# A change to a kernel

A Trainium2 kernel in Tile for eight cores. Each change is traced through the code before it is run; then its result is given, and at the end why.

## The inputs

From the reference program:

~~~python
D_MODEL = 2048
BATCH = 1
SEQ = 256
DEPTH = 1
MEM_LEN = 256
EPS = 1e-6
GLA_HEADS = 4
GLA_DK = D_MODEL // (4 * GLA_HEADS)
GLA_DV = D_MODEL // (2 * GLA_HEADS)
GLA_GATE_RANK = 16
GLA_TAU = 16.0
GLA_CHUNK = 64
SG_GROUPS = 4
SG_DIM = D_MODEL // (2 * SG_GROUPS)
SG_CHUNK = 128
XA_HEADS = 4
XA_DIM = D_MODEL // (2 * XA_HEADS)
BRANCH_W = D_MODEL // 2
N_BRANCH = 3
D_FF = 256 * ((8 * D_MODEL // 3 + 255) // 256)
IN_SPLITS = (GLA_HEADS * GLA_DK,
             GLA_HEADS * GLA_DK,
             GLA_HEADS * GLA_DV,
             GLA_HEADS * GLA_DV,
             GLA_GATE_RANK,
             SG_GROUPS * SG_DIM,
             SG_GROUPS * SG_DIM,
             XA_HEADS * XA_DIM,
             N_BRANCH * D_MODEL)
IN_WIDTH = 12304
kernel_name = "hybrid_gla_gmlp_memxattn_macaron"
_first_inputs = setup_float32
_narrow_inputs = setup_float32
~~~

The reference program's inputs, by name, type and shape, before any split over the cores:

~~~text
x: bfloat16 [1, 256, 2048]
mem: bfloat16 [1, 256, 2048]
ffn1_norm: bfloat16 [1, 2048]
ffn1_w_gate: bfloat16 [1, 2048, 5632]
ffn1_w_up: bfloat16 [1, 2048, 5632]
ffn1_w_down: bfloat16 [1, 5632, 2048]
mix_norm: bfloat16 [1, 2048]
mem_norm: bfloat16 [1, 2048]
w_in: bfloat16 [1, 2048, 12304]
gla_w_gate_up: bfloat16 [1, 16, 512]
gla_gate_bias: bfloat16 [1, 512]
gla_out_norm: bfloat16 [1, 4, 256]
sg_ln_g: bfloat16 [1, 4, 256]
sg_ln_b: bfloat16 [1, 4, 256]
sg_w_s: bfloat16 [1, 4, 128, 128]
sg_b_s: bfloat16 [1, 4, 128]
w_kv_mem: bfloat16 [1, 2048, 2048]
w_branch: bfloat16 [1, 3, 1024, 2048]
w_out: bfloat16 [1, 2048, 2048]
ffn2_norm: bfloat16 [1, 2048]
ffn2_w_gate: bfloat16 [1, 2048, 5632]
ffn2_w_up: bfloat16 [1, 2048, 5632]
ffn2_w_down: bfloat16 [1, 5632, 2048]
final_norm: bfloat16 [2048]
~~~

## The kernel

This version passes the check below. Parts that the changes do not touch are left out, as marked.

~~~python
import numpy as np
import concourse.bass as bass
from concourse import mybir
ALL = ("core_a", "core_b", "hbm")
HEAD = ("core_a", "core_b")
def input_shard_spec():
    return {
        "ffn1_w_gate": (None, None, ALL),
        "ffn1_w_up": (None, None, ALL),
        "ffn1_w_down": (None, ALL, None),
        "ffn2_w_gate": (None, None, ALL),
        "ffn2_w_up": (None, None, ALL),
        "ffn2_w_down": (None, ALL, None),
        "mix_norm": (None, ALL),
        "ffn2_norm": (None, ALL),
        "w_branch": (None, None, None, ALL),
        "w_out": (None, None, ALL),
        "gla_w_gate_up": (None, None, HEAD),
        "gla_gate_bias": (None, HEAD),
        "gla_out_norm": (None, HEAD, "hbm"),
        "sg_ln_g": (None, HEAD, None),
        "sg_ln_b": (None, HEAD, None),
# ... lines 23 to 25 left out
BF = mybir.dt.bfloat16
F32 = mybir.dt.float32
OP = mybir.AluOpType
AF = mybir.ActivationFunctionType
AX = mybir.AxisListType
G8 = [list(range(8))]
EPS = 1e-6
I32 = mybir.dt.int32
KO = [0, 2, 4, 6, 8, 10, 12, 14, 1, 3, 5, 7, 9, 11, 13, 15]
def kernel(tc, ins, outs):
    nc = tc.nc
    V, S, T, P, Y = nc.vector, nc.scalar, nc.tensor, nc.gpsimd, nc.sync
    out = outs[0][0]
    pid = nc.partition_id()
    head = pid // 2
    half = pid % 2
    with (
        tc.sbuf_pool(name="cst", bufs=1) as cst,
        tc.sbuf_pool(name="wts", bufs=1) as wts,
        tc.sbuf_pool(name="act", bufs=1) as act,
        tc.sbuf_pool(name="tmp", bufs=2) as tmp,
        tc.psum_pool(name="ps", bufs=6) as ps,
        tc.psum_pool(name="pt", bufs=2) as pt,
    ):
        nstream = [0]
        def acc():
            return ps.tile([128, 512], F32, name="acc", tag="acc")
        def tp(shape, dt):
            return pt.tile(shape, dt, name="tp", tag="tp")
        def xchg(kind, dst, src, pat, **kw):
            nstream[0] += 1
            with tc.collective(replica_groups=G8, shared_outs=[dst], sems=1, stream=f"x{nstream[0]}") as cc:
                (r,) = cc.sems
                inc = cc.remote_dma_broadcast_einops(dst, src, remote_sem=r, **{kind: pat}, **kw)
                cc.wait_inc(r, inc, acquire=[dst])
        chain = []
        L = {}
        held = {}
        depth = [8]
        def after(d, other):
            tc.add_manual_dep(d.ins, other.ins.name, mybir.DependencyInfo(mybir.DependencyClass.Sync, mybir.DependencyReason.DATA), reason="pace")
        def load(dst, src):
            d = Y.dma_start(out=dst, in_=src)
            if len(chain) >= depth[0]:
                after(d, chain[-depth[0]])
            chain.append(d)
            return d
        def small(dst, src):
            return P.dma_start(out=dst, in_=src)
# ... lines 75 to 85 left out
        ident = cst.tile([128, 128], BF, name="ident")
        load(ident[:], ident_d[:])
        xsb = act.tile([128, 2, 2048], BF, name="xs", tag="s4")
        xs = [xsb[:, i, :] for i in range(2)]
        def load_x(j):
            for i in range(2):
                load(xs[i][:, 1024 * j:1024 * j + 1024], ins["x"][0, 128 * i:128 * i + 128, 1024 * j:1024 * j + 1024])
        load_x(0)
        vr1 = cst.tile([16, 128], BF, name="vr1")
        S.dma_start(out=vr1[:], in_=ins["ffn1_norm"][0].rearrange("(r c) -> r c", c=128))
        identf = cst.tile([128, 128], F32, name="identf")
        V.tensor_copy(identf[:], ident[:])
        vr = cst.tile([48, 128], BF, name="vr")
        V.memset(vr[:], 0.0)
        small(vr[16:32, :], ins["mem_norm"][0].rearrange("(r c) -> r c", c=128))
        small(vr[32:34, :], ins["mix_norm"][0].rearrange("(r c) -> r c", c=128))
        small(vr[34:36, :], ins["ffn2_norm"][0].rearrange("(r c) -> r c", c=128))
        small(vr[36:37, :], ins["gla_gate_bias"][0].rearrange("(r c) -> r c", c=128))
        small(vr[37:38, :], ins["gla_out_norm"][0])
        small(vr[38:39, :], ins["sg_b_s"][0])
        pack = cst.tile([128, 256], F32, name="pack")
        mask = pack[:, 0:128]
        blk = pack[:, 128:256]
        ones = cst.tile([128, 128], BF, name="ones")
        V.memset(ones[:], 1.0)
        onesf = cst.tile([128, 128], F32, name="onesf")
        V.memset(onesf[:], 1.0)
        scan1 = cst.tile([128, 256], F32, name="scan1")
        V.memset(scan1[:], 1.0)
        pwm = acc()
        for _ in range(6):
            T.matmul(pwm[:], ones[:], scan1[:].bitcast(BF), start=True, stop=True)
        vec = cst.tile([128, 48], F32, name="vec")
        vecb = cst.tile([128, 48], BF, name="vecb")
        def wtile(shape, name, off):
            return wts.tile(shape, BF, name=name, offset=off)
        def load_gu(n, groups, step, also=lambda k0: None):
            sg = ins[f"ffn{n}_w_gate"][0].rearrange("(k p) f -> p k f", p=128)
            su = ins[f"ffn{n}_w_up"][0].rearrange("(k p) f -> p k f", p=128)
            ks, k0 = [], 0
            for g in groups:
                w = wtile([128, g, 1408], f"wgu{n}_{k0}", 2816 * k0)
                a = KO[k0] if step == 2 else k0
                sl = slice(a, a + step * (g - 1) + 1, step)
                d = load(w[:, :, 0:704], sg[:, sl, :])
                L[f"gu{n}_{k0}b"] = load(w[:, :, 704:1408], su[:, sl, :])
                L[f"gu{n}_{k0}"] = d
                ks += [w[:, j, :] for j in range(g)]
                k0 += g
                also(k0)
            return ks
        def load_d(n):
            src = ins[f"ffn{n}_w_down"][0]
            wd = []
            for j in range(5):
                w = wtile([128, 2048], f"wd{n}_{j}", 45056 + 4096 * j)
                load(w[:], src[128 * j:128 * j + 128, :])
                wd.append(w)
            w0 = wtile([128, 1024], f"wd{n}_5", 45056 + 4096 * 5)
            for u in range(2):
                (Y.dma_start if u == 0 else load)(w0[64 * u:64 * u + 64, :], src[640:704, 1024 * u:1024 * u + 1024])
            return wd, w0
        def rstd_of(dst, *parts):
            n = dst.shape[-1]
            vh = tmp.tile([128, 4], F32, name="nvh")[:, 0:n]
            yi = tmp.tile([128, 4], I32, name="nyi")[:, 0:n]
            y = tmp.tile([128, 4], F32, name="ny")[:, 0:n]
            w = tmp.tile([128, 4], F32, name="nw")[:, 0:n]
# ... lines 154 to 169 left out
        def diag(rc):
            dg = tmp.tile([128, 256], F32, name="dg", tag="sg")
            for i in range(2):
                V.tensor_scalar(dg[:, 128 * i:128 * i + 128], identf[:], rc[:, i:i + 1], None, op0=OP.mult)
            return dg
        def gain_T(src, dst, gcol, i, j, parts):
            def tr(p, c, n):
                for m in range(n):
                    a = 8 * j + c + m
                    T.transpose(p[:, m, :], src[i][:, 128 * a:128 * a + 128], ident[:])
# ... lines 180 to 182 left out
            for c, n, e, big in parts:
                if big == "share":
                    p = whole[:, c:c + n, :]
                else:
                    t = ps.tile([128, n, 128], BF, name="acc", tag="acc") if big else tp([128, n, 128], BF)
# ... lines 188 to 193 left out
                else:
                    for m in range(n):
                        S.activation(o[:, m, :], p[:, m, :], AF.Copy, scale=vec[:, gcol + a + m:gcol + a + m + 1])
        def tok_ss(src, name):
            ss = act.tile([128, 2], F32, name=f"ss_{name}")
            junk = act.tile([128, 2048], BF, name="junk", tag="mga0")
            for i in range(2):
                S.activation(junk[:], src[i][:], AF.Square, accum_out=ss[:, i:i + 1])
            return ss
        def tok_rstd(ss, name):
            rc = act.tile([128, 2], F32, name=f"rc_{name}")
            rstd_of(rc[:], (ss[:], 1.0 / 2048, EPS))
            return rc, diag(rc)
        def tok_bc(dg, name, tag="rbx"):
            p = tp([128, 256], F32)
            T.matmul(p[:], onesf[:], dg[:], start=True, stop=True)
            rb = act.tile([128, 256], F32, name=f"rb_{name}", tag=tag)
            S.copy(rb[:], p[:])
            return rb
        def ffn(wg, wd, wd0, ks, rhs, rb, rc2, hook, lead=0):
            banks = [acc() for _ in range(6)]
            def dst(m):
                return banks[m // 2][:, 256 * (m % 2):256 * (m % 2) + 256]
            def mm(i, m, t=None):
                o = 640 if m == 10 else 128 * (m // 2) + 768 * (m % 2)
                d, b = (dst(m), rhs(ks[i])) if t is None else (dst(m)[:, 128 * t:128 * t + 128], rhs(ks[i], t))
                T.matmul(d, wg[i][:, o:o + 128], b, start=(i == 0 and m % 2 == 0 and t != 1), stop=(i == 15 and (m % 2 == 1 or m == 10)), skip_group_check=True)
# ... lines 221 to 243 left out
            hT = act.tile([128, 5, 256], BF, name="hT", tag="hT")
            h0 = act.tile([128, 256], BF, name="h0", tag="h0")
            sg0 = act.tile([64, 256], F32, name="sg0", tag="sg0")
            rbv = None
            for m in (5, 0, 1, 2, 3, 4):
# ... lines 249 to 254 left out
                sg = sg0 if m == 5 else tmp.tile([128, 256], F32, name="sg", tag="sg")
                V.tensor_tensor(sg[0:pr, :], banks[m][0:pr, 0:256], rbv[0:pr, :], op=OP.mult)
                S.activation(sg[0:pr, :], sg[0:pr, :], AF.Silu)
                if m == 5:
                    continue
                lo = banks[m - 1][64:128, 256:512] if m else banks[5][64:128, 0:256]
                V.tensor_tensor(hT[0:64, m, :], sg[0:64, :], lo, op=OP.mult)
                V.tensor_tensor(hT[64:128, m, :], sg[64:128, :], banks[m][0:64, 256:512], op=OP.mult)
            for u in range(2):
                V.tensor_tensor(h0[64 * u:64 * u + 64, :], sg0[:], banks[4][64:128, 256:512], op=OP.mult)
            hook("h", 0)
            for hf in range(2):
                part = act.tile([128, 2048], BF, name=f"part{hf}", tag=f"part{hf}")
                tl = slice(128 * hf, 128 * hf + 128)
                cols = [(512 * n, 512) for n in range(4)]
                if hf and lead:
                    cols[3:] = [(1536, 256), (1792, 256)]
                N = len(cols)
                pd = [acc() for _ in range(N)]
                five = [(n, 5) for n in (0, 2, 1, 3, 4)[0:N]]
                if hf:
# ... lines 276 to 282 left out
                for x, (n, k) in enumerate(seq):
                    lo, w = cols[n]
                    if k == 5:
                        u = lo // 1024
                        T.matmul(pd[n][:, 0:w], h0[64 * u:64 * u + 64, tl], wd0[64 * u:64 * u + 64, lo - 1024 * u:lo - 1024 * u + w], start=(first[n] == 5), stop=(end[n] == 5))
                    else:
                        T.matmul(pd[n][:, 0:w], hT[:, k, tl], wd[k][:, lo:lo + w], start=(first[n] == k), stop=(end[n] == k))
                    if k == end[n]:
                        o = part[:, lo:lo + w]
                        sc = rc2[:, hf:hf + 1]
                        if n % 2:
                            last = S.activation(o, pd[n][:, 0:w], AF.Copy, scale=sc)
                        else:
                            last = V.tensor_scalar(o, pd[n][:, 0:w], sc, None, op0=OP.mult)
                        held["part"] = part
                        hook(f"d{hf}", n)
                    hook(f"s{hf}", x)
                yield part, last
        with tc.manual_schedule(engines={mybir.EngineType.PE, mybir.EngineType.SP, mybir.EngineType.DVE, mybir.EngineType.Activation}):
            ms = [act.tile([128, 2048], BF, name=f"ms{i}", tag=f"ms{i}") for i in range(2)]
            pair = cst.tile([8, 128], F32, name="pair")
            def also(k0):
                if k0 == 6:
                    load_x(1)
                if k0 == 8:
                    load(pack[:], pack_d[:])
                    Y.dma_start(out=pair[:], in_=pair_d[bass.ds(head, 1), :, :].rearrange("a r p -> (a r) p"))
            wg1 = load_gu(1, [1, 1, 2, 2, 2, 2, 2, 2, 2], 1, also)
            depth[0] = 3
            wd1, wd01 = load_d(1)
            for i in range(2):
                load(ms[i][:], ins["mem"][0, 128 * i:128 * i + 128, :])
            xo = act.tile([128, 2, 256], BF, name="xo")
            Y.dma_start(out=xo[:], in_=ins["x"][0].rearrange("(i p) f -> p i f", p=128)[:, :, bass.ds(pid * 256, 256)])
            gu = cst.tile([16, 128], BF, name="gu")
            small(gu[:], ins["gla_w_gate_up"][0])
            lng1 = cst.tile([1, 2, 256], BF, name="lng1")
            small(lng1[:, 0, :], ins["sg_ln_g"][0])
            small(lng1[:, 1, :], ins["sg_ln_b"][0])
            ws = cst.tile([128, 128], BF, name="ws")
            small(ws[:], ins["sg_w_s"][0, 0])
            fg8 = cst.tile([8, 256], BF, name="fg8")
            small(fg8[:], ins["final_norm"].rearrange("(b f) -> b f", b=8))
            sel8 = cst.tile([8, 128], F32, name="sel8")
            small(sel8[:], sel8_d[:])
            win = ins["w_in"][0].rearrange("(k p) f -> p k f", p=128)
            wkv_s = ins["w_kv_mem"][0].rearrange("(k p) f -> p k f", p=128)
            wkv = wtile([128, 16, 384], "wkv", 15872)
            for j in range(2):
                load(wkv[:, 8 * j:8 * j + 8, 0:256], wkv_s[:, 8 * j:8 * j + 8, bass.ds(head * 256, 256)])
            for j in range(2):
                load(wkv[:, 8 * j:8 * j + 8, 256:384], wkv_s[:, 8 * j:8 * j + 8, bass.ds(pid * 128 + 1024, 128)])
            wk = wtile([128, 16, 128], "wk", 0)
            wv = wtile([128, 16, 144], "wv", 8192)
            wr = wtile([128, 16, 128], "wr", 28160)
            def load_h(dst, off, name):
                for j in range(2):
                    d = load(dst[:, 8 * j:8 * j + 8, :], win[:, 8 * j:8 * j + 8, bass.ds(off, 128)])
                    L[f"{name}{j}"] = d
            load_h(wv[:, :, 0:128], pid * 128 + 1024, "wv")
            load(wv[:, :, 128:144], win[:, :, 3072:3088])
            load_h(wk, head * 128 + half * 512, "wk")
            wxq = wtile([128, 16, 256], "wxq", 33792)
            for j in range(2):
                d = load(wxq[:, 8 * j:8 * j + 8, :], win[:, 8 * j:8 * j + 8, bass.ds(head * 256 + 5136, 256)])
                L[f"wxq{j}"] = d
            load_h(wr, pid * 128 + 2048, "wr")
            wsg = wtile([128, 16, 512], "wsg", 69632)
            for j in range(2):
                L[f"wsg{j}"] = load(wsg[:, 8 * j:8 * j + 8, 0:256], win[:, 8 * j:8 * j + 8, bass.ds(head * 256 + 3088, 256)])
                load(wsg[:, 8 * j:8 * j + 8, 256:512], win[:, 8 * j:8 * j + 8, bass.ds(head * 256 + 4112, 256)])
            wga = wtile([128, 16, 768], "wga", 45056)
            for i in (2, 1, 0):
                for j in range(2):
                    L[f"wga{i}{j}"] = load(wga[:, 8 * j:8 * j + 8, 256 * i:256 * i + 256], win[:, 8 * j:8 * j + 8, bass.ds(pid * 256 + (6160 + 2048 * i), 256)])
            wb = wtile([128, 24, 256], "wb", 16896)
            wbs = ins["w_branch"][0].rearrange("b (k p) f -> p b k f", p=128)
            for i in (2, 0, 1):
                L[f"wb{i}"] = load(wb[:, 8 * i:8 * i + 8, :], wbs[:, i])
            wo = wtile([128, 16, 256], "wo", 33792)
            wos = ins["w_out"][0].rearrange("(k p) f -> p k f", p=128)
            for j in range(2):
                L[f"wo{j}"] = load(wo[:, 8 * j:8 * j + 8, :], wos[:, 8 * j:8 * j + 8, :])
            wg2 = load_gu(2, [2] * 8, 1)
            wd2, wd02 = load_d(2)
            xT = act.tile([128, 16, 256], BF, name="xT", tag="s8c")
            pv = tp([128, 16], BF)
            T.transpose(pv[:], vr1[:], ident[0:16, 0:16])
            V.tensor_copy(vecb[:, 0:16], pv[:])
            V.tensor_copy(vec[:, 0:16], pv[:])
            for c, e, big in ((0, "V", False), (4, "S", True)):
                for i in range(2):
                    gain_T(xs, xT, 0, i, 0, [(c, 4, e, big)])
            ssx = act.tile([128, 2, 2], F32, name="ssx")
            rcxh = act.tile([128, 2], F32, name="rcxh")
            def x_ss(j):
                junk = act.tile([128, 2048], BF, name="junk", tag="mga0")
                for i in range(2):
                    S.activation(junk[:, 0:1024], xs[i][:, 1024 * j:1024 * j + 1024], AF.Square, accum_out=ssx[:, j, i:i + 1])
            def x_rest(i):
                if i == 0:
                    x_ss(1)
                gain_T(xs, xT, 0, i, 1, [(0, 5, "V", False), (5, 3, "S", False)])
            def x_norm():
                ss = act.tile([128, 2], F32, name="ss_x")
                V.tensor_tensor(ss[:], ssx[:, 0, :], ssx[:, 1, :], op=OP.add)
                rcx, held["dgx"] = tok_rstd(ss, "x")
                V.tensor_scalar(rcxh[:], rcx[:], 0.5, None, op0=OP.mult)
            x_ss(0)
            wsT = cst.tile([128, 128], BF, name="wsT")
            bsh = cst.tile([128, 1], F32, name="bsh")
            ngb = cst.tile([128, 1], F32, name="ngb")
            lngb = cst.tile([128, 2, 256], F32, name="lngb")
            fgb = cst.tile([128, 256], F32, name="fgb")
            def setup(n):
                if n == 0:
                    pv = tp([128, 48], BF)
                    T.transpose(pv[:], vr[:], ident[0:48, 0:48])
                    V.tensor_copy(vec[:, 16:48], pv[:, 16:48])
                    V.tensor_copy(vecb[:, 16:48], pv[:, 16:48])
                if n == 1:
                    pw = tp([128, 128], BF)
                    T.transpose(pw[:], ws[:], ident[:])
                    V.scalar_tensor_tensor(wsT[:], pw[:], 0.5, mask, op0=OP.mult, op1=OP.mult)
                    V.tensor_scalar(bsh[:], vec[:, 38:39], 0.5, None, op0=OP.mult)
                    V.tensor_scalar(ngb[:], vec[:, 36:37], -1.0, None, op0=OP.mult)
                if n == 2:
                    pl = tp([128, 512], F32)
                    T.matmul(pl[:], ones[0:1, :], lng1[:].rearrange("a b c -> a (b c)"), start=True, stop=True)
                    S.copy(lngb[:].rearrange("p a b -> p (a b)"), pl[:])
            def setup_final():
                sel8b = cst.tile([8, 128], BF, name="sel8b")
                V.tensor_copy(sel8b[:], sel8[:])
                pf = tp([128, 256], F32)
                T.matmul(pf[:], sel8b[:], fg8[:], start=True, stop=True)
                S.copy(fgb[:], pf[:])
            def hook1(w, i):
                if w == "k" and 5 <= i <= 6:
# ... lines 421 to 425 left out
                if (w, i) == ("h", 0):
                    held["m"] = tok_ss(ms, "m")
                if (w, i) == ("s1", 22):
                    held["m"] = tok_rstd(held["m"], "m")
                if (w, i) == ("s0", 23):
                    held["mT"] = act.tile([128, 16, 256], BF, name="mT", tag="s8c")
                at = (("s0", 23), ("s1", 4), ("s1", 9), ("s1", 18))
                if (w, i) in at:
                    j = at.index((w, i))
                    gain_T(ms, held["mT"], 16, j // 2, j % 2, [(0, 5, "V", "share"), (5, 3, "S", "share")])
            rsb = []
            for hf, (part, last) in enumerate(ffn(wg1, wd1, wd01, list(range(16)), lambda k: xT[:, k, :], lambda: tok_bc(held["dgx"], "x"), rcxh, hook1)):
                rb_ = act.tile([128, 8, 256], BF, name=f"rs{hf}", tag=f"rs{hf}")
                xchg("rearrange", rb_[:], part[:].rearrange("p (s f) -> p s f", s=8), "R P S F -> S P R F")
                rsb.append(rb_)
            after(L["wk0"], last)
            mT = held["mT"]
            rcm, dgm = held["m"]
            px1 = [acc() for _ in range(2)]
            def fold(hf, c):
                d = px1[c][:, 128 * hf:128 * hf + 128]
                T.matmul(d, xo[:, hf, 128 * c:128 * c + 128], ident[:], start=True, stop=False)
                for r in range(8):
                    T.matmul(d, rsb[hf][:, r, 128 * c:128 * c + 128], ident[:], start=False, stop=(r == 7))
            def gather_x():
                return act.tile([128, 2, 8, 256], BF, name="ag_x", tag="s4")
            def send_x(g, n, hg):
                xchg("repeat", g[:, n], hg[:], "R p f -> S p R f")
            def sumsq(parts, name):
                p = tp([128, 256], F32)
                for lo, n, tiles in parts:
                    for c in range(2):
                        T.matmul(p[:, lo:lo + n], ones[:], tiles[c], start=(c == 0), stop=(c == 1))
                row = act.tile([1, 256], F32, name=f"row_{name}", tag="row")
                held["row"] = S.copy(row[:], p[0:1, :])
                rows = act.tile([8, 256], F32, name=f"rows_{name}", tag="rows")
                xchg("repeat", rows[:], row[:], "R p f -> S (R p) f")
                return rows
            def rstd_cols(rows, name):
                pc = tp([128, 2], F32)
                for i in range(2):
                    T.matmul(pc[:, i:i + 1], rows[:, 128 * i:128 * i + 128], onesf[0:8, 0:1], start=True, stop=True)
                rc = act.tile([128, 2], F32, name=f"rc_{name}")
                rstd_of(rc[:], (pc[:], 1.0 / 2048, EPS))
                return rc, diag(rc)
            fold(0, 0)
            fold(0, 1)
            kTm = act.tile([128, 2, 256], BF, name="kTm")
            kTl = act.tile([128, 2, 256], BF, name="kTl")
            pks = []
            def mem_k(c):
                pk = acc()[:, 0:256]
                for k in range(16):
                    T.matmul(pk, wkv[:, k, 128 * c:128 * c + 128], mT[:, k, :], start=(k == 0), stop=(k == 15))
                pks.append(pk)
            mem_k(0)
            rbm = tok_bc(dgm, "m", "rb_o")
            x1 = act.tile([128, 2, 256], F32, name="x1")
            x1g = act.tile([128, 2, 256], F32, name="x1g")
            xgb = gather_x()
            xg = [xgb[:, c] for c in range(2)]
            sqs = []
            for c in range(2):
                fold(1, c)
                hg = act.tile([128, 256], BF, name=f"hg{c}", tag=f"hg{c}")
                held["hg"] = V.tensor_scalar(hg[:], px1[c][:, 0:256], vec[:, 32 + c:33 + c], None, op0=OP.mult)
                send_x(xgb, c, hg)
                sq = tmp.tile([128, 256], BF, name="sq", tag="sqb")
                S.activation(sq[:], px1[c][:, 0:256], AF.Square)
                sqs.append(sq[:])
                S.copy(x1[:, c, :], px1[c][:, 0:256])
                V.tensor_scalar(x1g[:, c, :], x1[:, c, :], vec[:, 34 + c:35 + c], None, op0=OP.mult)
            mem_k(1)
            rows1 = sumsq([(0, 256, sqs)], "x1")
            after(L["wk1"], held["row"])
            for c in range(2):
                kf = tmp.tile([128, 256], F32, name="kf", tag="sg")
                V.tensor_tensor(kf[:], pks[c], rbm[:], op=OP.mult)
                V.tensor_copy(kTm[:, c, :], kf[:])
                V.tensor_tensor(kTl[:, c, :], kf[:], kTm[:, c, :], op=OP.subtract)
            vms = act.tile([128, 2, 128], BF, name="vms")
            for i in range(2):
                pvm = acc()[:, 0:128]
                for k in range(16):
                    T.matmul(pvm, mT[:, k, 128 * i:128 * i + 128], wkv[:, k, 256:384], start=(k == 0), stop=(k == 15))
                S.activation(vms[:, i, :], pvm, AF.Copy, scale=rcm[:, i:i + 1])
            vma = act.tile([128, 8, 256], BF, name="vma", tag="mga1")
            xchg("repeat", vma[:], vms[:].rearrange("p m c -> p (m c)"), "R p f -> S p R f")
            def hx(k):
                return xg[k % 2][:, k // 2, :]
            pvg = acc()
            for i in range(2):
                for n, k in enumerate(KO):
                    if i == 1 and n == 6:
                        rc1, dg1 = rstd_cols(rows1, "x1")
                    T.matmul(pvg[:, 256 * i:256 * i + 144], hx(k)[:, 128 * i:128 * i + 128], wv[:, k, :], start=(n == 0), stop=(n == 15))
            vg = act.tile([128, 2, 144], BF, name="vg")
            for i in range(2):
                V.tensor_scalar(vg[:, i, :], pvg[:, 256 * i:256 * i + 144], rc1[:, i:i + 1], None, op0=OP.mult)
            Kx = act.tile([128, 4, 2, 128], BF, name="Kx")
            V.memset(Kx[:], 0.0)
            hown = act.tile([128, 16, 128], BF, name="hown", tag="hT")
            for c in range(2):
                S.copy(hown[:, c:16:2, :], xg[c][:, :, bass.ds(half * 128, 128)])
            def proj(d, w):
                for n, k in enumerate(range(16)):
                    T.matmul(d, w[:, k, :], hx(k), start=(n == 0), stop=(n == 15))
            pqk = acc()
            proj(pqk[:, 0:256], wk)
            pg = tp([16, 256], BF)
            for i in range(2):
                T.transpose(pg[:, 128 * i:128 * i + 128], vg[:, i, 128:144], ident[:])
            glT = act.tile([16, 256], BF, name="glT")
            S.copy(glT[:], pg[:])
            rb1 = tok_bc(dg1, "x1", "rb_x1")
            vm = act.tile([128, 2, 256], BF, name="vm")
            for m in range(2):
                S.copy(vm[:, m, :].rearrange("p (s c) -> p s c", s=2), vma[:, bass.ds(head * 2, 2), 128 * m:128 * m + 128])
            qkb = act.tile([128, 256], BF, name="qkb")
            d = V.tensor_tensor(qkb[:], pqk[:, 0:256], rb1[:], op=OP.mult)
            after(L["wsg1"], d)
            qka = act.tile([128, 8, 256], BF, name="qka", tag="mga0")
            xchg("repeat", qka[:], qkb[:], "R p f -> S p R f")
            qk = act.tile([128, 2, 256], BF, name="qk")
            V.tensor_copy(qk[:], qka[:, bass.ds(head * 2, 2), :])
            qT, kT = qk[:, 0, :], qk[:, 1, :]
            rch = act.tile([128, 1], F32, name="rch")
            V.tensor_copy(rch[:], rc1[:, bass.ds(half, 1)])
            rcs = act.tile([128, 1], F32, name="rcs")
            V.tensor_scalar(rcs[:], rch[:], float(0.5 ** 0.5), None, op0=OP.mult)
            pxq = acc()
            def xq_mm(c):
                for n, k in enumerate(range(16)):
                    T.matmul(pxq[:, 128 * c:128 * c + 128], wxq[:, k, 128 * c:128 * c + 128], hown[:, k, :], start=(n == 0), stop=(n == 15))
            xq_mm(0)
            pz = tp([128, 256], F32)
            T.matmul(pz[:], gu[:], glT[:], start=True, stop=True)
            xq_mm(1)
            W1 = act.tile([128, 1024], F32, name="W1", tag="ms0")
            W2 = act.tile([128, 1024], F32, name="W2", tag="ms1")
            zm = W2[:, 768:1024]
            S.activation(zm, pz[:], AF.Softplus, bias=ngb[:], scale=-1.0)
            B = act.tile([128, 257], F32, name="B")
            V.memset(B[:, 0:1], 0.0)
            V.tensor_tensor_scan(B[:, 1:257], scan1[:], zm, 0.0, op0=OP.mult, op1=OP.add)
            nb = act.tile([128, 9], F32, name="nb")
            V.tensor_scalar(nb[:, 0:8], B[:, 16:241:32], -1.0 / 16, None, op0=OP.mult)
            V.tensor_scalar(nb[:, 8:9], B[:, 128:129], -1.0 / 16, None, op0=OP.mult)
            b128 = act.tile([128, 1], F32, name="b128")
            V.tensor_scalar(b128[:], B[:, 128:129], 1.0 / 16, None, op0=OP.mult)
            rbh = act.tile([128, 128], F32, name="rbh")
            S.copy(rbh[:], rb1[:, bass.ds(half * 128, 128)])
            xq = act.tile([128, 2, 128], BF, name="xq")
            xql = act.tile([128, 2, 128], BF, name="xql")
            xqf = tmp.tile([128, 2, 128], F32, name="xqf", tag="sg")
            for c in range(2):
                V.scalar_tensor_tensor(xqf[:, c, :], pxq[:, 128 * c:128 * c + 128], 1.0 / 16, rbh[:], op0=OP.mult, op1=OP.mult)
            V.tensor_copy(xq[:], xqf[:])
            V.tensor_tensor(xql[:], xqf[:], xq[:], op=OP.subtract)
            CL = float(np.exp(60.0))
            D = W1[:, 0:1024].rearrange("p (h d) -> p h d", h=2)
            offs = [0, 32, 96, 192]
            Dq = W2[:, 0:256]
            V.tensor_tensor(Dq.rearrange("p (b t) -> p b t", b=8), B[:, 1:257].rearrange("p (b t) -> p b t", b=8), B[:, 16:241:32].unsqueeze(2).to_broadcast([128, 8, 32]), op=OP.subtract)
            for i in range(4):
                n = 32 * (i + 1)
                for h in range(2):
                    S.activation(D[:, h, offs[i]:offs[i] + n], B[:, 1 + 128 * h:1 + 128 * h + n], AF.Exp, scale=1.0 / 16, bias=nb[:, 4 * h + i:4 * h + i + 1])
            S.activation(Dq, Dq, AF.Exp, scale=-1.0 / 16)
            S.activation(D[:, 0, 320:448], B[:, 1:129], AF.Exp, scale=1.0 / 16, bias=nb[:, 8:9])
            S.activation(D[:, 1, 320:448], B[:, 129:257], AF.Exp, scale=-1.0 / 16, bias=b128[:])
            kTv = kT.rearrange("p (h t) -> p h t", h=2)
            for i in range(4):
                n = 32 * (i + 1)
                V.scalar_tensor_tensor(Kx[:, i, :, 0:n], D[:, :, offs[i]:offs[i] + n], CL, kTv[:, :, 0:n], op0=OP.min, op1=OP.mult)
            ga = act.tile([128, 3, 512], BF, name="ga")
            def gate_stream():
                for i, c in ((2, 0), (1, 0), (2, 1), (1, 1), (0, 0), (0, 1)):
                        p = acc()
                        for n, k in enumerate(range(16)):
                            T.matmul(p[:, 0:256], wga[:, k, 256 * i + 128 * c:256 * i + 128 * c + 128], hx(k), start=(n == 0), stop=(n == 15))
                            if n == 15:
                                pend.append((p, i, c))
                            yield
            pend = []
            gates = gate_stream()
            def gate_out():
                while pend:
                    p, i, c = pend.pop(0)
                    gs2 = tmp.tile([128, 256], F32, name="gs2", tag="sg")
                    V.tensor_tensor(gs2[:], p[:, 0:256], rb1[:], op=OP.mult)
                    S.activation(ga[:, i, 256 * c:256 * c + 256], gs2[:], AF.Sigmoid)
            def fill(n, out=True):
                for _ in range(n):
                    next(gates, None)
                    if out:
                        gate_out()
            pr = acc()
            proj(pr[:, 0:256], wr)
            psg = acc()
            def sg_mm(lo, hi):
                for n, k in enumerate(range(16)):
                    if lo <= n < hi:
                        T.matmul(psg[:], hown[:, k, :], wsg[:, k, :], start=(n == 0), stop=(n == 15))
            sg_mm(0, 8)
            pss = tp([128, 256], F32)
            for n, (a, b) in enumerate(((xq, kTm), (xq, kTl), (xql, kTm))):
                for c in range(2):
                    T.matmul(pss[:], a[:, c, :], b[:, c, :], start=(n == 0 and c == 0), stop=(n == 2 and c == 1))
            nm = tmp.tile([128, 1], F32, name="nm")
            V.tensor_reduce(nm[:], pss[:], axis=AX.X, op=OP.max, negate=True)
            pe = act.tile([128, 256], F32, name="pe")
            sm = tmp.tile([128, 1], F32, name="sm")
            S.activation(pe[:], pss[:], AF.Exp, bias=nm[:], accum_out=sm[:])
            qx = act.tile([128, 256], BF, name="qx")
            held["qx"] = V.scalar_tensor_tensor(qx[:], Dq, CL, qT, op0=OP.min, op1=OP.mult)
            kd = act.tile([128, 128], BF, name="kd")
            V.tensor_tensor(kd[:], kT[:, 0:128], D[:, 0, 320:448], op=OP.mult)
            qe = act.tile([128, 128], BF, name="qe")
            held["qe"] = V.tensor_tensor(qe[:], qT[:, 128:256], D[:, 1, 320:448], op=OP.mult)
            rr = act.tile([128, 256], F32, name="rr")
            V.tensor_tensor(rr[:], pr[:, 0:256], rb1[:], op=OP.mult)
            sg_mm(8, 12)
            pkd = tp([128, 128], BF)
            T.transpose(pkd[:], kd[:], ident[:])
            kdt = act.tile([128, 128], BF, name="kdt")
            V.tensor_copy(kdt[:], pkd[:])
            pst = acc()[:, 0:256].rearrange("p (h t) -> p h t", h=2)
            for hf in range(2):
                for i in range(4):
                    T.matmul(pst[:, hf, 32 * i:32 * i + 32], Kx[:, i, hf, :], qx[:, 128 * hf + 32 * i:128 * hf + 32 * i + 32], start=True, stop=True)
            rsm = tmp.tile([128, 1], F32, name="rsm")
            V.reciprocal(rsm[:], sm[:])
            pb = act.tile([128, 256], BF, name="pb")
            V.tensor_scalar(pb[:], pe[:], rsm[:], None, op0=OP.mult)
            sT = act.tile([128, 2, 128], BF, name="sT")
# ... lines 662 to 666 left out
            Sb = act.tile([128, 128], BF, name="Sb")
            S.activation(Sb[:], pS[:], AF.Copy, scale=128.0 ** -0.5)
            ppt = tp([128, 2, 128], BF)
            for m in range(2):
                T.transpose(ppt[:, m, :], pb[:, 128 * m:128 * m + 128], ident[:])
            pT = act.tile([128, 2, 128], BF, name="pT")
            V.tensor_copy(pT[:], ppt[:])
            se = act.tile([128, 512], F32, name="se", tag="se2k")
            S.activation(se[:], psg[:], AF.Erf, scale=rcs[:])
            po = acc()
            fill(10)
            T.matmul(po[:, 0:128], vg[:, 0, 0:128], sT[:, 0, :], start=True, stop=True)
            T.matmul(po[:, 128:256], vg[:, 1, 0:128], sT[:, 1, :], start=True, stop=False)
            T.matmul(po[:, 128:256], Sb[:], qe[:], start=False, stop=True)
            osq = act.tile([128, 256], BF, name="osq")
            S.activation(osq[:], po[:, 0:256], AF.Square)
            pox = tp([128, 2, 128], F32)
            for c in range(2):
                for m in range(2):
                    T.matmul(pox[:, c, :], vm[:, m, 128 * c:128 * c + 128], pT[:, m, :], start=(m == 0), stop=(m == 1))
            sx = act.tile([128, 512], F32, name="sx", tag="sx2k")
            S.activation(sx[:], psg[:], AF.Copy, scale=rch[:])
            fill(6)
            pos = tp([128, 256], F32)
            T.matmul(pos[:], ones[:], osq[:], start=True, stop=True)
            orow = act.tile([1, 256], F32, name="orow")
            d = V.tensor_copy(orow[:], pos[0:1, :])
            after(L["wga01"], d)
            held["orow"] = d
            orows = act.tile([8, 256], F32, name="orows")
            xchg("repeat", orows[:], orow[:], "R p f -> S (R p) f")
            yx = act.tile([128, 256], BF, name="yx")
            d = S.copy(yx[:], pox[:].rearrange("p c t -> p (c t)"))
            after(d, held["orow"])
            yxa = act.tile([128, 8, 256], BF, name="yxa", tag="rs1")
            xchg("repeat", yxa[:], yx[:], "R p f -> S p R f")
            rsg = act.tile([128, 256], F32, name="rsg")
            S.activation(rsg[:], rr[:], AF.Sigmoid)
            V.scalar_tensor_tensor(se[:, 256:512], se[:, 256:512], 1.0, sx[:, 256:512], op0=OP.add, op1=OP.mult)
            st6 = tmp.tile([128, 6], F32, name="st6")
            V.bn_stats(st6[:], se[:, 256:512])
            mv = tmp.tile([128, 2], F32, name="mv")
# ... lines 709 to 711 left out
            vn = act.tile([128, 256], F32, name="vn")
            vnb = act.tile([128, 256], BF, name="vnb")
# ... lines 714 to 718 left out
            rcv = tmp.tile([128, 3], F32, name="rcv")
# ... lines 720 to 725 left out
            yg = act.tile([128, 256], BF, name="yg")
            V.tensor_tensor(yg[:], rsg[:], ors[:], op=OP.mult)
            yga = act.tile([128, 8, 256], BF, name="yga")
# ... lines 729 to 733 left out
            ysg = act.tile([128, 256], BF, name="ysg")
# ... lines 735 to 739 left out
            ysT = act.tile([128, 256], BF, name="ysT")
            d = S.copy(ysT[:], pys[:].rearrange("p c t -> p (c t)"))
            after(L["wb1"], d)
            ysa = act.tile([128, 8, 256], BF, name="ysa", tag="rs0")
            xchg("repeat", ysa[:], ysT[:], "R p f -> S p R f")
            fill(17)
            mg = act.tile([128, 2, 256], F32, name="mg", tag="se2k")
            mga = []
            def branch(i, h, c, p):
                for k in range(8):
                    if i == 0:
                        rhs = yga[:, k, 128 * h:128 * h + 128]
                    else:
                        rhs = (ysa, yxa)[i - 1][:, 2 * (k // 2) + h, 128 * (k % 2):128 * (k % 2) + 128]
                    T.matmul(p[:, 128 * c:128 * c + 128], wb[:, 8 * i + k, 128 * c:128 * c + 128], rhs, start=(k == 0), stop=(k == 7))
            def halves(t, h):
                return t.rearrange("p (c t) -> p c t", c=2)[:, :, 128 * h:128 * h + 128]
            for h in range(2):
                gz = tmp.tile([128, 512], F32, name="gz", tag="t2k")
                mgb = act.tile([128, 256], BF, name=f"mgb{h}")
# ... lines 760 to 773 left out
                m_ = act.tile([128, 8, 256], BF, name=f"mga{h}", tag=f"mga{h}")
                xchg("repeat", m_[:], mgb[:], "R p f -> S p R f")
                mga.append(m_)
            x2b = act.tile([128, 2, 256], BF, name="x2b")
# ... lines 778 to 780 left out
            x2 = act.tile([128, 2, 256], F32, name="x2", tag="sx2k")
            for h in range(2):
                hl = slice(128 * h, 128 * h + 128)
                hg = act.tile([128, 256], BF, name=f"hgx{h}", tag=f"hg{h}")
# ... lines 785 to 792 left out
                sq = tmp.tile([128, 256], BF, name="sq", tag="sqb")
# ... lines 794 to 796 left out
            rc2h = act.tile([128, 2], F32, name="rc2h")
            x2t = []
            def rhs2(k, t=None):
                f = slice(128 * (k % 2), 128 * (k % 2) + 128)
                return xg2[:, :, k // 2, f] if t is None else xg2[:, t, k // 2, f]
            epst = cst.tile([128, 1], F32, name="epst")
            V.memset(epst[:], EPS)
            rfs = []
            sel = act.tile([128, 1152], BF, name="sel", tag="ms0")
            def send_part(hf, b0, b1):
                if b0 == 0:
                    rfs.append(act.tile([128, 2048], BF, name=f"rf{hf}", tag=f"rs{hf}"))
                xchg("rearrange", rfs[hf][:, 256 * b0:256 * b1], held["part"][:, 256 * b0:256 * b1], "R (S t) f -> S (R t) f", sizes={"t": 16})
            def hook2(w, i):
                if (w, i) == ("h", 0):
                    warm = tmp.tile([128, 1], F32, name="sd")
# ... lines 813 to 817 left out
                if w == "k" and i in (1, 2):
# ... lines 819 to 822 left out
                    xt = act.tile([128, 256], BF, name=f"xt{hf}")
                    V.tensor_copy(xt[:], p[:])
                    xr = act.tile([128, 256], BF, name=f"xr{hf}")
# ... lines 826 to 840 left out
            fss = [tmp.tile([128, 1], F32, name="fss") for _ in range(2)]
            def fold_y(hf, lo, hi):
                if lo == 0:
                    T.matmul(pf[hf], ident[:], x2t[hf][:], start=True, stop=False)
                for b in range(lo, hi):
                    T.matmul(pf[hf], sel[:, 128 * b:128 * b + 128], rfs[hf][:, 256 * b:256 * b + 256], start=False, stop=(b == 7))
                if hi == 8:
                    fsq = tmp.tile([128, 256], F32, name="fsq", tag="sg")
                    S.activation(fsq[:], pf[hf], AF.Square, accum_out=fss[hf][:])
            def norm_y(hf):
                pq = tp([128, 1], F32)
                T.matmul(pq[:], blk, fss[hf][:], start=True, stop=True)
                sd = tmp.tile([128, 1], F32, name="sd")
                S.activation(sd[:], pq[:], AF.Sqrt, scale=1.0 / 2048, bias=epst[:])
                fr = tmp.tile([128, 1], F32, name="fr")
                V.reciprocal(fr[:], sd[:])
                y = tmp.tile([128, 256], BF, name="y")
                held["y"] = V.scalar_tensor_tensor(y[:], pf[hf], fr[:], fgb[:], op0=OP.mult, op1=OP.mult)
                ya = act.tile([128, 8, 256], BF, name=f"yf{hf}", tag=f"part{hf}")
                xchg("repeat", ya[:], y[:], "R (b t) f -> S (t b) R f", sizes={"b": 8, "t": 16})
                yas.append(ya)
# ... lines 862 to 871 left out
~~~

## The check

Each version is built for the chip and then run in the instruction-level simulator with its race detector on. The run must end, and the outputs must be finite and agree with the reference within bounds. A version can fail by a data race, a semaphore race, a deadlock, NaN or inf, wrong values, a read of memory that it has not written, or a refusal by the build. The simulator fills memory that was never written with NaN and refuses most reads of bytes that still belong to an earlier tile. Tile gives a tile its slot at its first write; tiles of one tag take their slots in the order in which the code first writes them, while other ready work may be reordered; a deadlock over slots is found when the kernel is built. The race detector takes semaphore waits and drains, with what follows from them, as order. Queue order serves between TensorE's matmuls and transposes, except in the row-tile case below; on another engine it does not order a compute instruction's write after an earlier compute instruction's read, whatever the distance. It also counts as data races, when nothing orders them, two engines on one PSUM bank and 32-partition quadrant, reads included; two matmuls from different row tiles of one tiling mode into one bank and quadrant; and two Pool instructions in which different Q7 cores both read or both write the same 16 partitions, the cores being counted from each operand's start partition. A wait on an engine's compute instruction covers its earlier compute instructions. Most reads of SBUF or PSUM bytes last written under another tensor's name are refused, padding included.

## Change 1, to the kernel above

~~~diff
--- before.py
+++ after.py
@@ -11,6 +11,7 @@
         "ffn2_w_gate": (None, None, ALL),
         "ffn2_w_up": (None, None, ALL),
         "ffn2_w_down": (None, ALL, None),
+        "w_kv_mem": (None, None, ALL),
         "mix_norm": (None, ALL),
         "ffn2_norm": (None, ALL),
         "w_branch": (None, None, None, ALL),
@@ -327,11 +328,9 @@
             small(sel8[:], sel8_d[:])
             win = ins["w_in"][0].rearrange("(k p) f -> p k f", p=128)
             wkv_s = ins["w_kv_mem"][0].rearrange("(k p) f -> p k f", p=128)
-            wkv = wtile([128, 16, 384], "wkv", 15872)
+            wkv = wtile([128, 16, 256], "wkv", 15872)
             for j in range(2):
-                load(wkv[:, 8 * j:8 * j + 8, 0:256], wkv_s[:, 8 * j:8 * j + 8, bass.ds(head * 256, 256)])
-            for j in range(2):
-                load(wkv[:, 8 * j:8 * j + 8, 256:384], wkv_s[:, 8 * j:8 * j + 8, bass.ds(pid * 128 + 1024, 128)])
+                load(wkv[:, 8 * j:8 * j + 8, :], wkv_s[:, 8 * j:8 * j + 8, :])
             wk = wtile([128, 16, 128], "wk", 0)
             wv = wtile([128, 16, 144], "wv", 8192)
             wr = wtile([128, 16, 128], "wr", 28160)
@@ -351,20 +350,6 @@
             for j in range(2):
                 L[f"wsg{j}"] = load(wsg[:, 8 * j:8 * j + 8, 0:256], win[:, 8 * j:8 * j + 8, bass.ds(head * 256 + 3088, 256)])
                 load(wsg[:, 8 * j:8 * j + 8, 256:512], win[:, 8 * j:8 * j + 8, bass.ds(head * 256 + 4112, 256)])
-            wga = wtile([128, 16, 768], "wga", 45056)
-            for i in (2, 1, 0):
-                for j in range(2):
-                    L[f"wga{i}{j}"] = load(wga[:, 8 * j:8 * j + 8, 256 * i:256 * i + 256], win[:, 8 * j:8 * j + 8, bass.ds(pid * 256 + (6160 + 2048 * i), 256)])
-            wb = wtile([128, 24, 256], "wb", 16896)
-            wbs = ins["w_branch"][0].rearrange("b (k p) f -> p b k f", p=128)
-            for i in (2, 0, 1):
-                L[f"wb{i}"] = load(wb[:, 8 * i:8 * i + 8, :], wbs[:, i])
-            wo = wtile([128, 16, 256], "wo", 33792)
-            wos = ins["w_out"][0].rearrange("(k p) f -> p k f", p=128)
-            for j in range(2):
-                L[f"wo{j}"] = load(wo[:, 8 * j:8 * j + 8, :], wos[:, 8 * j:8 * j + 8, :])
-            wg2 = load_gu(2, [2] * 8, 1)
-            wd2, wd02 = load_d(2)
             xT = act.tile([128, 16, 256], BF, name="xT", tag="s8c")
             pv = tp([128, 16], BF)
             T.transpose(pv[:], vr1[:], ident[0:16, 0:16])
@@ -438,9 +423,9 @@
                 rb_ = act.tile([128, 8, 256], BF, name=f"rs{hf}", tag=f"rs{hf}")
                 xchg("rearrange", rb_[:], part[:].rearrange("p (s f) -> p s f", s=8), "R P S F -> S P R F")
                 rsb.append(rb_)
-            after(L["wk0"], last)
+            after(L["wxq0"], last)
             mT = held["mT"]
-            rcm, dgm = held["m"]
+            dgm = held["m"][1]
             px1 = [acc() for _ in range(2)]
             def fold(hf, c):
                 d = px1[c][:, 128 * hf:128 * hf + 128]
@@ -470,16 +455,11 @@
                 return rc, diag(rc)
             fold(0, 0)
             fold(0, 1)
-            kTm = act.tile([128, 2, 256], BF, name="kTm")
-            kTl = act.tile([128, 2, 256], BF, name="kTl")
-            pks = []
-            def mem_k(c):
-                pk = acc()[:, 0:256]
-                for k in range(16):
-                    T.matmul(pk, wkv[:, k, 128 * c:128 * c + 128], mT[:, k, :], start=(k == 0), stop=(k == 15))
-                pks.append(pk)
-            mem_k(0)
-            rbm = tok_bc(dgm, "m", "rb_o")
+            pks = [acc()[:, 0:256] for _ in range(2)]
+            def mem_k(c, lo, hi):
+                for k in range(lo, hi):
+                    T.matmul(pks[c], wkv[:, k, 128 * c:128 * c + 128], mT[:, k, :], start=(k == 0), stop=(k == 15))
+            mem_k(0, 0, 8)
             x1 = act.tile([128, 2, 256], F32, name="x1")
             x1g = act.tile([128, 2, 256], F32, name="x1g")
             xgb = gather_x()
@@ -495,22 +475,24 @@
                 sqs.append(sq[:])
                 S.copy(x1[:, c, :], px1[c][:, 0:256])
                 V.tensor_scalar(x1g[:, c, :], x1[:, c, :], vec[:, 34 + c:35 + c], None, op0=OP.mult)
-            mem_k(1)
+            rbm = tok_bc(dgm, "m", "rb_o")
+            mem_k(0, 8, 16)
+            khl = act.tile([128, 2, 512], BF, name="khl", tag="mga1")
+            def mem_out(c):
+                kf = tmp.tile([128, 256], F32, name="kf", tag="sg")
+                cl = slice(256 * c, 256 * c + 256)
+                V.tensor_tensor(kf[:], pks[c], rbm[:], op=OP.mult)
+                V.tensor_copy(khl[:, 0, cl], kf[:])
+                held["lo"] = V.tensor_tensor(khl[:, 1, cl], kf[:], khl[:, 0, cl], op=OP.subtract)
+            mem_out(0)
             rows1 = sumsq([(0, 256, sqs)], "x1")
-            after(L["wk1"], held["row"])
-            for c in range(2):
-                kf = tmp.tile([128, 256], F32, name="kf", tag="sg")
-                V.tensor_tensor(kf[:], pks[c], rbm[:], op=OP.mult)
-                V.tensor_copy(kTm[:, c, :], kf[:])
-                V.tensor_tensor(kTl[:, c, :], kf[:], kTm[:, c, :], op=OP.subtract)
-            vms = act.tile([128, 2, 128], BF, name="vms")
-            for i in range(2):
-                pvm = acc()[:, 0:128]
-                for k in range(16):
-                    T.matmul(pvm, mT[:, k, 128 * i:128 * i + 128], wkv[:, k, 256:384], start=(k == 0), stop=(k == 15))
-                S.activation(vms[:, i, :], pvm, AF.Copy, scale=rcm[:, i:i + 1])
-            vma = act.tile([128, 8, 256], BF, name="vma", tag="mga1")
-            xchg("repeat", vma[:], vms[:].rearrange("p m c -> p (m c)"), "R p f -> S p R f")
+            mem_k(1, 0, 16)
+            mem_out(1)
+            after(L["wr0"], held["lo"])
+            kva = []
+            for n in range(2):
+                kva.append(wtile([128, 8, 512], f"kva{n}", 45056 + 8192 * n))
+                xchg("repeat", kva[n][:], khl[:, n, :], "R p f -> S p R f")
             def hx(k):
                 return xg[k % 2][:, k // 2, :]
             pvg = acc()
@@ -538,9 +520,25 @@
             glT = act.tile([16, 256], BF, name="glT")
             S.copy(glT[:], pg[:])
             rb1 = tok_bc(dg1, "x1", "rb_x1")
-            vm = act.tile([128, 2, 256], BF, name="vm")
-            for m in range(2):
-                S.copy(vm[:, m, :].rearrange("p (s c) -> p s c", s=2), vma[:, bass.ds(head * 2, 2), 128 * m:128 * m + 128])
+            kv = act.tile([128, 2, 512], BF, name="kv")
+            S.copy(kv[:], kva[0][:].rearrange("p (g h) f -> p g h f", g=2)[:, :, bass.ds(head, 1), :].rearrange("p g h f -> p g (h f)"))
+            kTl = act.tile([128, 2, 256], BF, name="kTl")
+            S.copy(kTl[:].rearrange("p c m -> p (c m)"), kva[1][:, bass.ds(head, 1), :].rearrange("p h f -> p (h f)"))
+            kTm = kv[:, 0, :].rearrange("p (c m) -> p c m", c=2)
+            wga = wtile([128, 16, 768], "wga", 45056)
+            for i in (2, 1, 0):
+                for j in range(2):
+                    L[f"wga{i}{j}"] = load(wga[:, 8 * j:8 * j + 8, 256 * i:256 * i + 256], win[:, 8 * j:8 * j + 8, bass.ds(pid * 256 + (6160 + 2048 * i), 256)])
+            wb = wtile([128, 24, 256], "wb", 16896)
+            wbs = ins["w_branch"][0].rearrange("b (k p) f -> p b k f", p=128)
+            for i in (2, 0, 1):
+                L[f"wb{i}"] = load(wb[:, 8 * i:8 * i + 8, :], wbs[:, i])
+            wo = wtile([128, 16, 256], "wo", 33792)
+            wos = ins["w_out"][0].rearrange("(k p) f -> p k f", p=128)
+            for j in range(2):
+                L[f"wo{j}"] = load(wo[:, 8 * j:8 * j + 8, :], wos[:, 8 * j:8 * j + 8, :])
+            wg2 = load_gu(2, [2] * 8, 1)
+            wd2, wd02 = load_d(2)
             qkb = act.tile([128, 256], BF, name="qkb")
             d = V.tensor_tensor(qkb[:], pqk[:, 0:256], rb1[:], op=OP.mult)
             after(L["wsg1"], d)
@@ -561,6 +559,12 @@
             pz = tp([128, 256], F32)
             T.matmul(pz[:], gu[:], glT[:], start=True, stop=True)
             xq_mm(1)
+            pvt = ps.tile([128, 2, 256], BF, name="acc", tag="acc")
+            for m in range(2):
+                for c in range(2):
+                    T.transpose(pvt[:, m, 128 * c:128 * c + 128], kv[:, 1, 256 * c + 128 * m:256 * c + 128 * m + 128], ident[:])
+            vm = act.tile([128, 2, 256], BF, name="vm")
+            S.copy(vm[:], pvt[:])
             W1 = act.tile([128, 1024], F32, name="W1", tag="ms0")
             W2 = act.tile([128, 1024], F32, name="W2", tag="ms1")
             zm = W2[:, 768:1024]
~~~

### Trace

**Step 1. The hunks.**
- `input_shard_spec`: `w_kv_mem` is split over ALL on its last axis.
- `wkv` becomes `[128, 16, 256]` at offset 15872, with two loads instead of four.
- The loads of `wga`, `wb`, `wo`, `wg2`, `wd2` leave the load block.
- The pace `after(L["wk0"], last)` becomes `after(L["wxq0"], last)`; `rcm` goes.
- `kTm`, `kTl` leave; `pks` holds two acc tiles; `mem_k` takes a k range.
- `tok_bc(dgm…)` moves; `khl` (tag mga1) and `mem_out` are new; `vms`, `vma` go; `kva0`, `kva1` sit in wts at 45056 and 53248, filled by two exchanges; `wr0` is paced on `held["lo"]`.
- `kv`, `kTl` are copied from `kva`; `kTm` becomes a view; the removed loads return here.
- `pvt` (acc) receives four transposes; `vm` is copied from it.

**Step 2. Does a core now hold the right columns?** The old reads were `head * 256` for K and `pid * 128 + 1024` for V, so the tensor has 1024 K columns, then 1024 V columns, 256 per head. A shard over ALL is 2048/8 = 256 columns. Shard index equals pid: `xo` takes `pid * 256` and is multiplied by the `mix_norm` shard under the same ALL. Cores 0 to 3 therefore hold K of heads 0 to 3, and cores 4 to 7 hold V of heads 0 to 3. `wkv_s[:, 8j:8j+8, :]` is `[128, 8, 256]` and matches its destination.

**Step 3. Selection after the gather.** `kva[0]` is `[128, 8, 512]`. With `(g h)` and g=2, rank is 4g + h. For pid 5, head is 2: g=0 gives rank 2 (K of head 2), g=1 gives rank 6 (V of head 2). For pid 0, ranks 0 and 4; for pid 7, ranks 3 and 7. `kTl` takes rank `head` of `kva[1]`, the low part of K. The merged `(h f)` has h of size 1, giving `[128, 2, 512]` and `[128, 512]`, which match the outputs. ACT copies SBUF to SBUF, a legal move.

**Step 4. Layout of K and V.** `mem_out(c)` writes column 256c + token with features on partitions, scaled per token by `rbm`. `kTm` as `p (c m) -> p c m` indexes the same places, and `b[:, c, :]` in the `pss` loop works on the view. For V, the block `kv[:, 1, 256c+128m : +128]` is features of chunk c by tokens of block m. Transposed, it lands in `pvt[:, m, 128c:…]`, tokens by features, just what `pox` reads as `vm[:, m, 128c:…]`. The per-token scale that `rcm` gave comes from `rbm`, so the values agree.

**Step 5. The bf16 transposes.** Four 128-column outputs start at bytes 0, 256, 512 and 768 of one bank: even, unit step and word-aligned. The Trainium skill's PSUM page says 1- or 2-byte transposes overwrite and never accumulate, and that such aligned pairs land at their own addresses. The bits cleared in that bank concern nothing else, since two live tiles do not share a bank. The output dtype BF equals the input's.

**Step 6. Can the split accumulation in `pks[0]` be broken?** `mem_k(0, 0, 8)` starts at k=0; k=8 to 15 follow after `fold(1, c)`. Between them come starts in the `px1` banks and the `tp` bank of `tok_bc`. None lies in the bank of `pks[0]`, so its bits stay set and k=8 adds. `fold(1, c)` with start clears bits of the `px1[c]` bank, but the finished columns 0:128 keep their data.

**Step 7. PSUM slots.** First writes of acc run `px1[0]`, `px1[1]`, `pks[0]`, `pks[1]`, `pvg`, `pqk`, `pxq`, `pvt`, `pr`, `psg`. Six fit up to `pqk`. `pxq` and `pvt` need `px1` or `pks` released; those are last read by the `sq`/`x1` copies and by `mem_out`, all written earlier and independent of `pxq`. `pr` and `psg` take the next ones. The readers of `pvt` (`S.copy(vm…)`) need nothing later. No cycle.

**Step 8. Does `dgm` survive until the later `tok_bc`?** It sits in tag sg with two slots. Between `tok_rstd(held["m"], "m")` and the moved line, the new loop allocates `sq` under sqb, not sg. `kf` for c=0 takes the other slot; `kf` for c=1 needs `dgm` freed, which the matmul of `tok_bc`, already issued on PE, does. `dg1` follows `kf` 0. Order kept.

**Step 9. The wts map.** `wkv` spans 15872 to 24064. `kva0` spans 45056 to 53248, `kva1` 53248 to 61440. Earlier there: `wd1_0` to `wd1_3`, last read by the second half of ffn 1. Later there: `wga`, 45056 to 69632. Could a peer's data land while this core still reads `wd1`? `shared_outs=[dst]` puts the destination under the collective, the form by which `yxa` reuses rs1, and the `wd1` releases depend on all their matmuls. Then the `wga` load: it is written after both copies, and the release of `kva` depends on those ACT reads, which themselves follow `wait_inc(…, acquire=[dst])`. That orders remote write, read and overwrite. Had the loads stayed above, `wga` would come first; they were moved.

**Step 10. SP order and deadlock.** SP's sequence is unchanged: `wkv`, `wv`, `wk`, `wxq`, `wr`, `wsg`, `wga`, `wb`, `wo`, gu2, d2. `wxq0` waits for `last`, in ffn 1. `wr0` waits for the second low subtraction, which needs `wkv`, `mT` and `rbm`, all before `wr`. `wsg1` waits for `qkb`, needing `wv`, `wk` and the x1 gather. `wga20` waits for the `kva` copies, which need every core's `mem_out`. On ACT these copies come after `rb1`, so `qkb` is not held by them. `wb` (16896 to 29184) waits for `proj(pr…, wr)`, on PE after `pvt`, which needs `kv`. `wga01` waits for `orow`, which needs `fill(10)` and `fill(6)`, reading only `wga20` and `wga21`. No cycle. Exchanges cannot sit behind these loads on SP, as the gu2 loads already wait on work after later exchanges.

**Step 11. Names, `khl`, and space.** `L["wga01"]` and `L["wb1"]` are read after the new load place; `L["wr0"]` exists from `load_h(wr…)`. Uses of `L` in the left-out part of `hook1` and `ffn` are not seen. `khl` is 2048 bytes inside mga1, whose size is 4096; its next tenant is the second `mga`, long after the sends. All 512 columns of both planes are written before each `xchg`. The act pool changes by +2048 (`kv`), −1024 (`kTm`), −512 (`vms`): 512 bytes. The total cannot be formed.

**Step 12. Weighing.** No fault was reached. The riskiest new access is the remote write into `kva` over `wd1`, later overwritten by `wga`; the lines closing it are `shared_outs=[dst]` with `acquire=[dst]`, and the loads' new place after `S.copy(kTl…)`. A pass is forecast, with remaining doubt about overlapping offsets as shared outputs.

Verdict before the run: it passes the check (chance of passing: 80 in 100).

### Result

The version passed the check.

## Why change 1 passed

A near version deadlocked:

~~~text
concourse.bass_interp.DeadlockException: Deadlock detected!
Tile ag_x_1515 (needed by I-1602, InstRemoteDMABroadcastHostgenTriggerAnt from kernel.py::58) is waiting for a slot of tag 's4' of pool 'act' (bufs=1); all of that tag's slots are held by ag_x_798.
If the tiles on a line above must be live at the same time, raise bufs= for their tag or give some of them another tag.
Core 0, ins I-243, InstDMACopy from kernel.py::69 deadlocked waiting for instruction I-1204, InstTensorCopy from kernel.py::697 to complete in instruction I-243
Core 0, ins I-245, InstDMACopy from kernel.py::69 deadlocked waiting for instruction I-243, InstDMACopy from kernel.py::69 to start in instruction I-245
[cut]
~~~

From that version to this one:

~~~diff
--- before.py
+++ after.py
@@ -351,18 +351,4 @@
                 L[f"wsg{j}"] = load(wsg[:, 8 * j:8 * j + 8, 0:256], win[:, 8 * j:8 * j + 8, bass.ds(head * 256 + 3088, 256)])
                 load(wsg[:, 8 * j:8 * j + 8, 256:512], win[:, 8 * j:8 * j + 8, bass.ds(head * 256 + 4112, 256)])
-            wga = wtile([128, 16, 768], "wga", 45056)
-            for i in (2, 1, 0):
-                for j in range(2):
-                    L[f"wga{i}{j}"] = load(wga[:, 8 * j:8 * j + 8, 256 * i:256 * i + 256], win[:, 8 * j:8 * j + 8, bass.ds(pid * 256 + (6160 + 2048 * i), 256)])
-            wb = wtile([128, 24, 256], "wb", 16896)
-            wbs = ins["w_branch"][0].rearrange("b (k p) f -> p b k f", p=128)
-            for i in (2, 0, 1):
-                L[f"wb{i}"] = load(wb[:, 8 * i:8 * i + 8, :], wbs[:, i])
-            wo = wtile([128, 16, 256], "wo", 33792)
-            wos = ins["w_out"][0].rearrange("(k p) f -> p k f", p=128)
-            for j in range(2):
-                L[f"wo{j}"] = load(wo[:, 8 * j:8 * j + 8, :], wos[:, 8 * j:8 * j + 8, :])
-            wg2 = load_gu(2, [2] * 8, 1)
-            wd2, wd02 = load_d(2)
             xT = act.tile([128, 16, 256], BF, name="xT", tag="s8c")
             pv = tp([128, 16], BF)
@@ -540,4 +526,18 @@
             S.copy(kTl[:].rearrange("p c m -> p (c m)"), kva[1][:, bass.ds(head, 1), :].rearrange("p h f -> p (h f)"))
             kTm = kv[:, 0, :].rearrange("p (c m) -> p c m", c=2)
+            wga = wtile([128, 16, 768], "wga", 45056)
+            for i in (2, 1, 0):
+                for j in range(2):
+                    L[f"wga{i}{j}"] = load(wga[:, 8 * j:8 * j + 8, 256 * i:256 * i + 256], win[:, 8 * j:8 * j + 8, bass.ds(pid * 256 + (6160 + 2048 * i), 256)])
+            wb = wtile([128, 24, 256], "wb", 16896)
+            wbs = ins["w_branch"][0].rearrange("b (k p) f -> p b k f", p=128)
+            for i in (2, 0, 1):
+                L[f"wb{i}"] = load(wb[:, 8 * i:8 * i + 8, :], wbs[:, i])
+            wo = wtile([128, 16, 256], "wo", 33792)
+            wos = ins["w_out"][0].rearrange("(k p) f -> p k f", p=128)
+            for j in range(2):
+                L[f"wo{j}"] = load(wo[:, 8 * j:8 * j + 8, :], wos[:, 8 * j:8 * j + 8, :])
+            wg2 = load_gu(2, [2] * 8, 1)
+            wd2, wd02 = load_d(2)
             qkb = act.tile([128, 256], BF, name="qkb")
             d = V.tensor_tensor(qkb[:], pqk[:, 0:256], rb1[:], op=OP.mult)
~~~

The version holds because of where the late weight loads are written. `kva0` and `kva1` lie at 45056 to 61440 in `wts`, inside the 45056 to 69632 that `wga` takes. Each address range serves `wd1`, then `kva`, then `wga`, then `wd2`, in the order in which the code writes them. Here `wga = wtile([128, 16, 768], "wga", 45056)` comes after `S.copy(kTl[:]...)`, the last read of `kva`, so all that `wga` needs from `kva` is the end of these copies.

The near version differs only in having that block, with gu2 and d2, up in the load section, before the exchanges fill `kva`. There `wga` takes the range first, and `kva` must wait until `wga` and what follows it at these offsets are finished with. The gate matmuls that read `wga` read the x1 gather and run well after the `kva` copies; `after(L["wga01"], d)` also holds a load for `orow`, which does not itself read `kva` but lies, in the program order of ACT and PE, behind the `kva` copies and the memory attention. The message agrees: an InstDMACopy from `load` waits for the InstTensorCopy of line 697, which a count from the marked left-out lines and the hunk offsets gives as the `orow` copy, and the next load waits behind it. The second `ag_x` waiting for `s4`, still held by the first, is likely a consequence: the first gather's readers never finish.

On a chip. No chip run of this version is shown, and a pass in the simulator leaves that open.

The trace in hindsight. Steps 9 and 10 decided it: Step 9 gave the order `wd1`, `kva`, `wga` and said that loads left above would put `wga` first, which is the near version; Step 10 walked the waits.

Step 10 is false in "SP's sequence is unchanged: `wkv`, `wv`, `wk`": `wkv` now has two loads, not four. The order of tensors is as stated.

Step 9's "Could a peer's data land while this core still reads `wd1`?" was closed on the meaning of `shared_outs`, a guess about the builder; the clean run settles it for the simulator. Step 11 named left-out lines of `hook1` and `ffn` that might read `L`; the build succeeding settles that too. The closing doubt about overlapping offsets as shared outputs is settled the same way.

To carry over. When a gathered buffer is placed at a fixed offset that later weights also use, check that the loads of those weights are written after the buffer's first write, and follow every pacing wait on them for a path back to that buffer.
